# A change to a kernel

A Trainium2 kernel in Tile. Each change is traced through the code before it is run; then its result is given, and at the end why.

## The inputs

From the reference program:

~~~python
D_MODEL = 1024
BATCH = 1
SEQ = 256
DEPTH = 2
CHUNK = 64
WINDOW = 128
WIN_CHUNKS = WINDOW // CHUNK
BAND = (WIN_CHUNKS + 1) * CHUNK
HEAD_DIM = 64
ATTN_WIDTH = D_MODEL // 2
N_Q_HEADS = ATTN_WIDTH // HEAD_DIM
N_KV_HEADS = N_Q_HEADS // 4
KV_WIDTH = N_KV_HEADS * HEAD_DIM
LRU_WIDTH = D_MODEL
LRU_BLOCKS = 16
LRU_BLOCK = LRU_WIDTH // LRU_BLOCKS
CONV_WIDTH = 4
LRU_C = 8.0
N_MEM = 256
MEM_HEADS = 4
MEM_WIDTH = D_MODEL // 2
MEM_HEAD_DIM = MEM_WIDTH // MEM_HEADS
N_BRANCH = 3
D_FF = 11 * D_MODEL // 4
EPS = 1e-6
IN_WIDTH = ATTN_WIDTH + 2 * KV_WIDTH + 2 * LRU_WIDTH + MEM_WIDTH + N_BRANCH * D_MODEL
DEPTH_2 = 1
ATT_PATTERNS = ((128, 1), (512, 4), (2048, 16))
N_ATT_GROUPS = 3
HEADS_PER_GROUP = 4
ATT_HEADS = N_ATT_GROUPS * HEADS_PER_GROUP
ATT_WIDTH = ATT_HEADS * HEAD_DIM
ATT_OUT_WIDTH = HEADS_PER_GROUP * HEAD_DIM
REL_BUCKETS = 32
REL_MAX_DIST = 2048
RWKV_HEADS = 8
RWKV_HEAD_DIM = 64
RWKV_WIDTH = RWKV_HEADS * RWKV_HEAD_DIM
DECAY_LORA = 64
def setup_inputs(seed=0):
    out = dict(first_inputs(seed))
    for name, value in second_inputs(seed + 1).items():
        if name != "x":
            out[name + "_2"] = value
    return out
def setup_inputs(seed=0):
    import zlib
    import numpy as np
    out = dict(_drawn_inputs(seed))
    spreads = {}
    factors = {'attn_sinks': 3.327,
     'lru_ba': 4.538,
     'lru_bx': 3.173,
     'mem_norm': 2.995,
     'q_norm_gain_2': 8.0,
     'k_norm_gain_2': 8.0,
     'rwkv_w_up_2': 2.938,
     'rwkv_ln_b_2': 4.74,
     'b_group_router_2': 23.426,
     'rwkv_a0_2': 2.764,
     'b_expert_router_2': 3.284}
    for name, (base, spread) in spreads.items():
        noise = np.random.default_rng([zlib.crc32(name.encode()), seed]).standard_normal(out[name].shape)
        drawn = base * np.exp(spread * noise) if base else spread * noise
        out[name] = jnp.asarray(drawn.astype(out[name].dtype))
    for name, factor in factors.items():
        out[name] = (out[name] * factor).astype(out[name].dtype)
    return out
~~~

## The kernel

This version passes the check below. Parts that the changes do not touch are left out, as marked.

~~~python
import math
from contextlib import ExitStack
import numpy as np
import concourse.bass as bass, concourse.tile as tile
from concourse import mybir
F32=mybir.dt.float32; F32R=mybir.dt.float32r
AF=mybir.ActivationFunctionType; ALU=mybir.AluOpType; AX=mybir.AxisListType
PSUM=bass.MemoryType.PSUM
P=128
D=1024
def fm(a):
    return np.ascontiguousarray(np.asarray(a).reshape(-1,128).T)
def tiles(W):
    K,N=W.shape
    return W.reshape(K//128,128,N//128,128).transpose(2,0,1,3)
# ... lines 16 to 52 left out
    def add(s,name,a):
        s.at[name]=(s.n,s.n+a.shape[1]); s.n+=a.shape[1]; s.parts.append(np.ascontiguousarray(a,dtype=np.float32) if a.dtype!=np.float32 else a)
# ... lines 55 to 79 left out
    T=lambda a: np.ascontiguousarray(np.asarray(a)[0].T.reshape(8,128,256).transpose(1,0,2))
# ... lines 81 to 94 left out
class Stream:
    def __init__(s,c,dram): s.c=c; s.dram=dram; s.pos=0; s.reached=None; s.turns=None
    def begin(s,h):
        if h==0: s.raw=s.c.ring.tile([P,2048],F32,tag="ring",name="raw")
        s.c.nc.sync.dma_start(out=s.raw[:,h*1024:h*1024+1024],in_=s.dram[0][:,h*1024:h*1024+1024])
    def _load(s):
        c=s.c; nc=c.nc; i=s.pos
        if i and i%16==0:
            with c.tc.high_priority() if i>16 else ExitStack():
                s.raw=c.ring.tile([P,2048],F32,tag="ring",name="raw")
                s.ins=nc.sync.dma_start(out=s.raw,in_=s.dram[i//16]).ins
        if i%8==0:
            with c.tc.high_priority():
                s.wh=c.wsp.tile([P,1024],F32R,tag="wh",name="wh"); s.wl=c.wsp.tile([P,1024],F32R,tag="wl",name="wl")
                r=s.raw[:,(i%16)*128:(i%16)*128+1024]
                nc.scalar.copy(s.wh,r)
                e=nc.gpsimd if s.turns and s.turns[i//8%len(s.turns)] else nc.vector
                e.tensor_tensor(s.wl,r,s.wh.bitcast(F32),op=ALU.subtract)
            if s.reached: s.reached(s.wh)
    def next(s,n=1):
        s._load()
        o=(s.pos%8)*128; s.pos+=n
        return s.wh[:,o:o+128*n],s.wl[:,o:o+128*n]
W5=[P,512]
def slot(c,tag,shape=None):
    f=c.view[tag]; t=f.pop(0); f.append(t)
    return t if shape==W5 else t.rearrange("p (a b) -> p a b",a=2)
def parts(t): return [t[:,a:a+512] for a in range(0,t.shape[1],512)]
def pst(c,tag,name,shape=None): return c.where["p",tag].tile(shape or [P,2,256],F32,tag=tag,name=name,bufs=c.PT[tag])
def blk(c,tag,name,dt=F32,shape=None):
    if tag in c.view: return slot(c,tag,shape)
    return c.where["b",tag].tile(shape or [P,2,256],dt,tag=tag,name=name,bufs=c.BT[tag])
def bc(r,n=2): return r.unsqueeze(1).to_broadcast([P,n,256])
def flat(t): return t.rearrange("p a b -> p (a b)")
def mm3(c,ps,X,k,start,stop):
    nc=c.nc; XH,XL=X; wh,wl=c.st.next()
    nc.tensor.matmul(ps,wh,XH[k],start=start,stop=False)
    nc.tensor.matmul(ps,wh,XL[k],start=False,stop=False)
    nc.tensor.matmul(ps,wl,XH[k],start=False,stop=stop)
def mmc(c,ps,X,k,start,stop):
    nc=c.nc; wh,wl=c.st.next()
    nc.tensor.matmul(flat(ps),wh,X.cat(k),start=start,stop=False)
    nc.tensor.matmul(ps[:,0,:],wl,X[0][k],start=False,stop=stop)
def gemm_tile(c,K,X,name,o,tag="d"):
# ... lines 139 to 144 stand in the diff
    ps=[pst(c,"d" if j<3 else "a",name) for j in range(len(outs))]
    for k0 in range(0,8,2):
        for j in range(len(outs)):
            for k in (k0,k0+1): mmc(c,ps[j],X,k,k==0,k==7)
    for z,o in zip(ps,outs): both(c,z,o)
def gemm_pair(c,K,X,name="g",n=2,tag="d"):
    ps=pst(c,tag,name)
    for j in range(n):
        for k in range(K): mm3(c,ps[:,j,:],X,k,k==0,k==K-1)
    return ps
def gemm_first(c,X,name,n=4):
    ps=[pst(c,"d" if j<3 else "a",name)[:,0,:] for j in range(n)]
    for k0 in range(0,8,2):
        for j in range(n):
            for k in (k0,k0+1): mm3(c,ps[j],X,k,k==0,k==7)
    return ps
def gemm_last(c,K,X,name):
    ps=[pst(c,"d",name)[:,0,:] for j in range(2)]
    for j in range(2):
        for k in range(K): mm3(c,ps[j],X,k,k==0,k==K-1)
    return ps
def halves(ps,*ts):
    if isinstance(ps,list): return [(ps[i],i,1)+tuple(t[:,i,:] for t in ts) for i in range(len(ps))]
    return [(ps,0,2)+ts]
def scaled(c,t,ps,R):
    for s,i,n,o in halves(ps,t): c.nc.vector.tensor_tensor(o,s,R if n==1 else bc(R),op=ALU.mult)
def add_out(c,t,ps,x,R):
    v=c.nc.vector
    for s,i,n,o,xi in halves(ps,t,x):
        if R is None: v.scalar_tensor_tensor(o,s,0.5,xi,op0=ALU.mult,op1=ALU.add)
        else:
            v.scalar_tensor_tensor(o,s,0.5,R if n==1 else bc(R),op0=ALU.mult,op1=ALU.mult)
            v.tensor_tensor(o,xi,o,op=ALU.add)
C4=[P,2,2,256]
def split_cat(c,x,tag):
    t=blk(c,tag,"hl",F32R,C4)
    c.nc.scalar.copy(t[:,:,0,:],x)
# ... lines 182 to 193 left out
def add_tile(c,t,x,R):
    v=c.nc.vector
    if R is None: v.scalar_tensor_tensor(t,t,0.5,x,op0=ALU.mult,op1=ALU.add)
# ... lines 197 to 199 left out
def split_scaled(c,xs,g,tag):
    nc=c.nc
    H=[];L=[]
    for j,x in enumerate(xs):
        h=blk(c,tag,"xh",F32R); lo=blk(c,tag,"xl",F32R)
        for i in range(2):
            k=2*j+i
            nc.scalar.activation(h[:,i,:],x[:,i,:],AF.Copy,scale=g[:,k:k+1])
            nc.vector.scalar_tensor_tensor(lo[:,i,:],x[:,i,:],g[:,k:k+1],h[:,i,:].bitcast(F32),op0=ALU.mult,op1=ALU.subtract)
        H.append(h);L.append(lo)
    return FMt(H),FMt(L)
def split(c,x,tag):
    nc=c.nc
    h=blk(c,tag,"h",F32R); lo=blk(c,tag,"l",F32R)
    nc.scalar.copy(h,x)
    nc.vector.tensor_tensor(lo,x,h.bitcast(F32),op=ALU.subtract)
    return h,lo
def row_scale(c,xs,eps=1e-6,spread=True):
# ... lines 218 to 226 left out
    ps=pst(c,"r","psn")
# ... lines 228 to 237 left out
    Rb=c.sm.tile([P,256],F32,tag="rb",name="rb",bufs=2)
    nc.vector.tensor_copy(Rb,ps[:,1,:])
    return Rb,rt
def ffn(c,xs,g):
    nc=c.nc
    X=scaled_cat(c,xs,g); Rb,_=row_scale(c,xs)
    T=[]
    for p in range(11):
        t=blk(c,"t","t"); u=blk(c,"t","u")
        if p==0: gemm_begin(c,X,"g",[z[:,i,:] for z in (t,u) for i in range(2)])
        else:
            for i in range(2): gemm_tile(c,8,X,"g",t[:,i,:],"da"[i])
        nc.vector.tensor_tensor(t,t,bc(Rb),op=ALU.mult)
        nc.scalar.activation(t,t,AF.Silu)
        if p:
            for i in range(2): gemm_tile(c,8,X,"u",u[:,i,:],"da"[i])
        nc.vector.tensor_tensor(t,t,u,op=ALU.mult)
        T.append(split_cat(c,t,"hid"))
    X=Cat(T)
    ys=[]
    for p in range(4):
        t=xblk(c)
        for i in range(2):
            gemm_tile(c,22,X,"d",t[:,i,:]); add_tile(c,t[:,i,:],xs[p][:,i,:],Rb)
# ... lines 262 to 278 left out
    T=lambda n: c.kl.tile([P,16],F32,name=n)
# ... lines 280 to 293 left out
def mem_kv(c,l,ins):
# ... lines 295 to 298 left out
    if l==0:
        Rb,rt=row_scale(c,mem)
        c.Rmb=c.kl.tile([P,256],F32,name="Rmb"); nc.vector.tensor_copy(c.Rmb,Rb)
        c.rmt=c.kl.tile([P,2],F32,name="rmt"); nc.vector.tensor_copy(c.rmt,rt)
    X=split_scaled(c,mem,vec(c,('mem_norm',l)),"lru")
    ks=[]
    for p in range(2):
        ps=gemm_pair(c,8,X,"mk")
        k=blk(c,"kv","mk"); scaled(c,k,ps,c.Rmb); ks.append(k)
    ps=[pst(c,"d",f"mv{t}",W5) for t in range(2)]
# ... lines 309 to 316 left out
    for t in range(2):
        v=blk(c,"kv","mv",F32,W5)
        nc.vector.tensor_scalar(v,ps[t],c.rmt[:,t:t+1],None,op0=ALU.mult); vs.append(v)
    return FMt(ks),vs
def lru_gates(c,l,xr,bd):
# ... lines 322 to 324 left out
    for p in range(4):
        o=blk(c,"lru","xc")
        for i in range(2):
            k=2*p+i; x=xr[p]
# ... lines 329 to 332 left out
    hs=[]; ba=vec(c,('lru_ba',l)); bx=vec(c,('lru_bx',l)); A=[];U=[];M=[]
    for p in range(4):
# ... lines 335 to 351 left out
        A.append(tr);U.append(tg);M.append(mu)
    one=c.sm.tile([P,1],F32,tag="one",name="one",bufs=1)
    v.tensor_scalar(one,M[3][:,0,0:1],0.0,1.0,op0=ALU.mult,op1=ALU.add)
    for mu in M: nc.scalar.activation(mu,mu,AF.Sqrt,bias=one)
    for a,tg,mu in zip(A,U,M):
# ... lines 357 to 361 left out
def win_attention(c,l,q,k,vT):
# ... lines 363 to 374 left out
        ps=pst(c,"a","ws",W5)
# ... lines 376 to 392 left out
    for ip in range(2):
        po=pst(c,"a","wo")
# ... lines 395 to 405 left out
                nc.tensor.matmul(po[sl,ii,:],vtok[:,0,sl],T[:,0:256],start=True,stop=False)
                nc.tensor.matmul(po[sl,ii,128:256],vtok[:,1,sl],T[:,256:384],start=False,stop=True)
        out.append(split(c,po,"at"))
    return FMt([o[0] for o in out]),FMt([o[1] for o in out])
def mem_attention(c,cq,kv):
    nc=c.nc; v=nc.vector
    k,vs=kv; sc=128.0**-0.5
    den=c.sm.tile([P,4,2],F32,tag="mden",name="mden",bufs=1)
    nm=c.sm.tile([P,4,2],F32,tag="mnm",name="mnm",bufs=1)
    out=[]
    for hp in range(2):
        po=pst(c,"a","mo")
        for hh in range(2):
            h=2*hp+hh
            ps=pst(c,"a","ms")
            for b in range(2):
                nc.tensor.matmul(ps[:,b,:],cq[h][:,b*128:b*128+128],k[h],start=True,stop=True)
            v.tensor_reduce(nm[:,h,:],ps,AX.X,ALU.max)
            v.tensor_scalar(nm[:,h,:],nm[:,h,:],-sc,None,op0=ALU.mult)
            s=blk(c,"at","s")
            for b in range(2):
                nc.scalar.activation(s[:,b,:],ps[:,b,:],AF.Exp,scale=sc,bias=nm[:,h,b:b+1],accum_out=den[:,h,b:b+1])
            v.reciprocal(den[:,h,:],den[:,h,:])
            for b in range(2):
                v.tensor_scalar(s[:,b,:],s[:,b,:],den[:,h,b:b+1],None,op0=ALU.mult)
            pt=pst(c,"a","mpt",[P,2,2,128])
            for kb in range(2):
                for b in range(2): nc.tensor.transpose(pt[:,kb,b,:],s[:,b,kb*128:kb*128+128],c.ident)
            T=blk(c,"at","mT"); nc.scalar.copy(T.rearrange("p a b -> p (a b)"),pt.rearrange("p a b c -> p (a b c)"))
            for kb in range(2):
                nc.tensor.matmul(po[:,hh,:],vs[kb][:,h*128:h*128+128],T[:,kb,:],start=(kb==0),stop=(kb==1))
        out.append(split(c,po,"at"))
    return FMt([o[0] for o in out]),FMt([o[1] for o in out])
def mixer(c,l,xs,ins):
    nc=c.nc; v=nc.vector
    X=scaled_cat(c,xs,vec(c,('mix_norm',l))); Rb,_=row_scale(c,xs)
# ... lines 442 to 461 stand in the diff
        y=blk(c,"g","y")
        for i in range(2): gemm_tile(c,8,X,"yr",y[:,i,:])
        v.tensor_tensor(y,y,bc(Rb),op=ALU.mult)
        z=blk(c,"t","z"); nc.scalar.activation(z,y,AF.Square)
        v.scalar_tensor_tensor(z,z,1/0.044715,y,op0=ALU.add,op1=ALU.mult)
        nc.scalar.activation(z,z,AF.Tanh,scale=0.044715*float(np.sqrt(2/np.pi)))
        v.scalar_tensor_tensor(z,z,1.0,y,op0=ALU.add,op1=ALU.mult)
        v.scalar_tensor_tensor(z,z,0.5,hs[p],op0=ALU.mult,op1=ALU.mult)
        LH.append(split_cat(c,z,"hid"))
    lr=Cat(LH)
    gb=vec(c,('gate_bias',l))
    gt=[]; gtt={}; GT=(0,1,2,3,4,4,5,5,0,1,2,3)
    for p in range(12):
        m=GT[p]
        if m not in gtt: gtt[m]=[blk(c,"hid","gt",F32,C4),0]
        t=gtt[m][0][:,gtt[m][1]]; gtt[m][1]+=1
        for i in range(2): gemm_tile(c,8,X,"gt",t[:,i,:])
        v.tensor_tensor(t,t,bc(Rb),op=ALU.mult)
        for i in range(2): nc.scalar.activation(t[:,i,:],t[:,i,:],AF.Tanh,scale=0.5,bias=gb[:,2*p+i:2*p+i+1])
        gt.append(t)
    MH=[]
# ... lines 483 to 489 stand in the diff
            m=g
        MH.append(split_cat(c,m,"hid"))
    return out_products(c,Cat(MH),xs,[xblk(c) for p in range(4)])
def out_products(c,M,xs,ts):
    gemm_begin(c,M,"wo",[t[:,i,:] for t in ts[:2] for i in range(2)])
    for p in range(4):
        for i in range(2):
            if p>1: gemm_tile(c,8,M,"wo",ts[p][:,i,:])
            add_tile(c,ts[p][:,i,:],xs[p][:,i,:],None)
    return ts
CB={"X":4,"t":4,"n":3}; CP={"d":3}
LB={"hid":11,"g":8,"lru":12,"at":9,"kv":4}; LP={"a":3,"r":2}
NX=6; NRING=2; NW=3
def pools(c,ex):
    tc=c.tc
    c.where={}; c.BT={}; c.PT={}
    c.kp=ex.enter_context(tc.tile_pool(name="kp",bufs=1))
    c.xp=ex.enter_context(tc.tile_pool(name="xp",bufs=1,reuse_waits="tile"))
    c.ep=ex.enter_context(tc.tile_pool(name="ep",bufs=1,reuse_waits="tile"))
    c.view={"x":parts(c.xp.tile([P,2048],F32,tag="xa",name="xa"))+parts(c.xp.tile([P,1024],F32,tag="xb",name="xb"))}
    c.ring=ex.enter_context(tc.tile_pool(name="ring",bufs=NRING))
    c.dr=ex.enter_context(tc.tile_pool(name="dr",bufs=1,space=bass.MemoryType.DRAM))
def phase(c,ex,name,BT,PT):
    tc=c.tc
    c.sm=ex.enter_context(tc.tile_pool(name="sm"+name,bufs=2,reuse_waits="tile"))
    c.kl=ex.enter_context(tc.tile_pool(name="kl"+name,bufs=1,reuse_waits="tile"))
    if BT: blocks(c,ex,name,BT)
    if PT: banks(c,ex,name,PT)
def banks(c,ex,name,PT):
    c.PT.update(PT)
    p=ex.enter_context(c.tc.tile_pool(name="ps"+name,bufs=1,space=PSUM,reuse_waits="tile"))
    for t in PT: c.where["p",t]=p
def blocks(c,ex,name,BT,side="left"):
    c.BT.update(BT)
    b=ex.enter_context(c.tc.tile_pool(name="blk"+name,bufs=1,side=side,reuse_waits="tile"))
    for t in BT: c.where["b",t]=b
def xblk(c,name="x",shape=None): return slot(c,"x",shape)
def layers(c,ins):
# ... lines 528 to 535 left out
    for l in range(c.nl):
# ... lines 537 to 540 left out
        c.kv=mem_kv(c,l,ins)
# ... lines 542 to 546 left out
    I=lambda n: np.asarray(inp[n+'_2'][0])
# ... lines 548 to 572 left out
    I=lambda n: np.asarray(inp[n+'_2'])
# ... lines 574 to 584 left out
    same=(s//32==t//32)
# ... lines 586 to 595 left out
RB={"rw":20,"hc":1}; AB={"A0":1,"A1":1,"A2":1,"A3":1}; HP={"r":3,"a":2}
# ... lines 597 to 605 left out
    ps=pst(c,"r","psn")
# ... lines 607 to 624 left out
    return R[1],R[0],r[:,2:4]
def hyb_consts(c,ins):
    nc=c.nc; v=nc.vector
    c.hc=blk(c,"hc","hc",F32,[P,1026]); nc.scalar.dma_start(out=c.hc,in_=ins['hc'])
    c.H={n:c.hc[:,a:b] for n,(a,b) in HC.items()}
    T=lambda n,w: c.kp.tile([P,w],F32,name=n)
    c.gfg1=T("gfg1",8); v.tensor_tensor(c.gfg1,vec(c,'final_norm'),vec(c,'norm1'),op=ALU.mult)
    c.omu=T("omu",15); v.tensor_scalar(c.omu,vec(c,'mu'),-1.0,1.0,op0=ALU.mult,op1=ALU.add)
    c.hw0=T("hw0",4); v.tensor_scalar(c.hw0,vec(c,'w0'),0.5,None,op0=ALU.mult)
    c.ha0=T("ha0",4); v.tensor_scalar(c.ha0,vec(c,'a0'),0.5,None,op0=ALU.mult)
    c.ka2=vec(c,'k_a')
    c.oka=T("oka",4); v.tensor_scalar(c.oka,c.ka2,-1.0,1.0,op0=ALU.mult,op1=ALU.add)
    c.qkg=T("qkg",3); v.scalar_tensor_tensor(c.qkg,vec(c,'qg'),0.125,vec(c,'kg'),op0=ALU.mult,op1=ALU.mult)
    c.mh16=T("mh16",16); v.memset(c.mh16,-0.5)
def bias_rows_out(c,ins):
    nc=c.nc
    a=blk(c,"t","btab",F32,W5); o=blk(c,"t","boh",F32,W5)
    nc.scalar.dma_start(out=a[:32,:12],in_=ins['btab']); nc.scalar.dma_start(out=a[32:35,:12],in_=ins['sel'])
    nc.scalar.dma_start(out=o[:35,:384],in_=ins['boh'])
    ps=pst(c,"r","psb",W5)
    nc.tensor.matmul(ps[:12,:384],a[:35,:12],o[:35,:384],start=True,stop=True)
    r=blk(c,"t","brow",F32,W5); nc.scalar.copy(r[:12,:384],ps[:12,:384])
    d=c.dr.tile([P,12,384],F32,name="dbias")
    e=c.dr.tile([1,12,384],F32,name="drow")
    nc.scalar.dma_start(out=e.rearrange("a h u -> h (a u)"),in_=r[:12,:384])
    nc.scalar.dma_start(out=d.rearrange("q h u -> q (h u)"),in_=e.rearrange("a h u -> a (h u)").to_broadcast([P,12*384]))
    return d
def bias_block(c,d,j):
    b=blk(c,"bias","bias")
    src=bass.AP(tensor=d.tensor,offset=d.offset+127+2*j*384,ap=[[12*384-1,128],[384,2],[1,256]])
    c.nc.scalar.dma_start(out=b,in_=src)
    return b
def rwkv(c,X,Rb,lw,gu,gu2,ins):
    nc=c.nc; v=nc.vector; H=c.H
    B=lambda n,shape=None: blk(c,"rw",n,F32,shape)
    T=lambda n,shape=None: blk(c,"t",n,F32,shape)
    B8=lambda n: c.r8.tile([P,4,4,128],F32,tag="u",name=n)
# ... lines 662 to 677 stand in the diff
        v.tensor_scalar(t,t,0.5,0.5,op0=ALU.mult,op1=ALU.add)
    ld=[];ta=[];gg=[]; bk=B8("bk")
    cD=-0.5*math.exp(-0.5)
    for p in range(2):
        ps=pst(c,"r","lo"); t=B("ld")
        for i in range(2):
            k=2*p+i; sl=slice(k*128,k*128+128)
            nc.tensor.matmul(ps[:,i,:],lw[:64,sl],lo[:64,0,:],start=True,stop=True)
            nc.scalar.activation(t[:,i,:],ps[:,i,:],AF.Tanh,scale=0.5,bias=c.hw0[:,k:k+1])
        v.tensor_scalar(t,t,cD,cD,op0=ALU.mult,op1=ALU.add); ld.append(t)
        ps=pst(c,"r","lo"); t=part(bk,p)
        for i in range(2):
            k=2*p+i; sl=slice(k*128,k*128+128)
            nc.tensor.matmul(ps[:,i,:],lw[64:128,sl],lo[64:128,0,:],start=True,stop=True)
            nc.scalar.activation(t[:,i,:],ps[:,i,:],AF.Tanh,scale=0.5,bias=c.ha0[:,k:k+1])
        v.tensor_scalar(t,t,0.5,0.5,op0=ALU.mult,op1=ALU.add); ta.append(t)
        ps=pst(c,"r","lo"); t=B("gg")
        for i in range(2):
            k=2*p+i; sl=slice(k*128,k*128+128)
            nc.tensor.matmul(ps[:,i,:],gu[:,sl],lo[:,1,:],start=True,stop=False)
            nc.tensor.matmul(ps[:,i,:],gu2[:32,sl],lo2[:32,0,:],start=False,stop=True)
        nc.scalar.copy(t,ps); gg.append(t)
    Pc=[];iP=[]; r8=B8("cv")
    for p in range(2):
        cs=part(r8,p); v.tensor_tensor_scan(flat(cs),H['rs'],flat(ld[p]),0.0,op0=ALU.mult,op1=ALU.add)
        nc.scalar.activation(ld[p],cs,AF.Exp); nc.scalar.activation(cs,cs,AF.Exp,scale=-1.0)
        Pc.append(ld[p]); iP.append(cs)
    pe=c.sm.tile([P,8,4],F32,tag="pe",name="pe",bufs=1)
    for p in range(2):
        v.tensor_copy(pe[:,:,2*p:2*p+2].rearrange("p n i -> p i n"),Pc[p][:,:,31::32])
    kkc=vec(c,'k_k'); k=[]
    rs=c.sm.tile([P,2,2,4],F32,tag="krs",name="krs",bufs=1)
    for p in range(2):
        k.append(mix(7+2*p,tag="a",o=part(bk,2+p)))
        ps=pst(c,"r","kss",W5)
        sq=T("ksq")
        for i in range(2): nc.scalar.activation(sq[:,i,:],k[p][:,i,:],AF.Square,scale=kkc[:,2*p+i:2*p+i+1])
# ... lines 715 to 721 left out
    r=[mix(3+2*p) for p in range(2)]; vv=[mix(11+2*p,o=part(r8,2+p)) for p in range(2)]
# ... lines 723 to 726 left out
        ps=pst(c,"r","kb")
# ... lines 728 to 747 left out
    def tok(get,put,by=None):
        for g in range(2):
            ps=pst(c,"r","tk",W5)
            for i in range(4):
                a=get(i)[:,g*128:g*128+128]; b=ps[:,i*128:i*128+128]
                if by is None: nc.tensor.transpose(b,a,c.ident)
# ... lines 754 to 761 left out
        ps=pst(c,"r","bo")
# ... lines 763 to 769 left out
    L=c.u8.tile([P,16,128],F32,tag="big",name="LT")
    RB={};ZI={};OV=[]; r8=B8("RB")
# ... lines 772 to 800 left out
    bt=[];kt=[]
    tok(lambda i: be[i//2][:,i%2,:],keep(bt,"bt")); tok(lambda i: ka[i//2][:,i%2,:],keep(kt,"kt"))
# ... lines 803 to 806 left out
    TT=c.u8.tile([P,16,128],F32,tag="big",name="TT"); nc.gpsimd.memset(TT,0.0)
# ... lines 808 to 818 left out
    yield
    YZ={}; bk=B8("YZ")
    for g in range(2):
        for j in range(2):
# ... lines 823 to 825 left out
            if not (g and j): yield
    c.un.free("LT")
    S=[None]; WC=[]; Qs={}
    def step(m):
        g,b=m//4,m%4; rows=slice(b*32,b*32+32)
        ps=pst(c,"r","wc",[P,2,4,64])
        for i in range(4):
            for j in range(2):
                h=2*i+j; hf=slice(j*64,j*64+64); cs=slice(h*64,h*64+64); y=YZ[g,j]
                if m: nc.tensor.matmul(ps[hf,0,i,:],y[rows,i,64:128],bt[g][rows,cs],start=True,stop=True)
                nc.tensor.matmul(ps[hf,1,i,:],kt[g][rows,cs],vt[g][rows,cs],start=True,stop=False)
# ... lines 837 to 849 left out
    on=[]
    rv=c.sm.tile([P,2,8],F32,tag="grv",name="grv",bufs=1)
    def reads(g):
        ps=pst(c,"r","qt",[P,4,128]); t=B("QT",[P,4,128]); tk=slice(g*128,g*128+128)
# ... lines 854 to 857 left out
            ps=pst(c,"r","ry",[P,4,64])
            for i in range(4): nc.tensor.matmul(ps[:,i,:],RB[g,j][:,i,:],YZ[g,j][:,i,0:64],start=True,stop=True)
            v.tensor_tensor(OV[g][:,j],OV[g][:,j],ps,op=ALU.add)
        Qs[g]=t
    def outputs(g):
        Q=Qs[g]
        o=OV[g]; sq=B("osq",[P,2,4,64]); o2=B("o2",[P,4,2,64])
        for j in range(2):
            ps=pst(c,"r","oo",[P,4,64]); hf=slice(j*64,j*64+64)
            if g==0: v.memset(ps[0:32],0.0)
            for b in range(g==0,4):
                for i in range(4):
                    nc.tensor.matmul(ps[b*32:b*32+32,i,:],Q[hf,i,b*32:b*32+32],S[4*g+b][hf,i,:],start=True,stop=True)
            v.tensor_tensor(o[:,j],o[:,j],ps,op=ALU.add)
            w=rv[:,g,4*j:4*j+4]
            nc.scalar.activation(sq[:,j].rearrange("p a b -> p (a b)"),o[:,j].rearrange("p a b -> p (a b)"),AF.Square)
            v.tensor_reduce(w,sq[:,j],AX.X,ALU.add)
            v.tensor_scalar(w,w,1/64,64e-5,op0=ALU.mult,op1=ALU.add)
            nc.gpsimd.tensor_tensor(w,w,c.mh16[:,:4],op=ALU.pow)
        for j in range(2): v.tensor_tensor(o2[:,:,j,:],o[:,j],rv[:,g,4*j:4*j+4].unsqueeze(2).to_broadcast([P,4,64]),op=ALU.mult)
        on.append(o2)
    for x in ((step,0),(step,1),(step,2),(advance,1),(step,3),(advance,2),(reads,0),(step,4),(advance,3),(outputs,0),(reads,1),(step,5),(advance,4),(step,6),(advance,5),(advance,6),(outputs,1)):
        x[0](x[1])
        if x==(reads,1): c.un.free("RB")
        if x==(step,6): c.un.free("YZ")
        yield
    OH=[];OL=[]
    for p in range(2):
        ps=pst(c,"r","ot")
        for i in range(2):
            for g in range(2):
                nc.tensor.transpose(ps[:,i,g*128:g*128+128],on[g][:,2*p+i].rearrange("p a b -> p (a b)"),c.ident)
        o=B("of"); v.tensor_tensor(o,ps,gg[p],op=ALU.mult); v.tensor_tensor(o,o,bon[p],op=ALU.add)
        h,lo_=split(c,o,"t"); OH.append(h);OL.append(lo_)
    c.rw=FMt(OH),FMt(OL)
def hyb_attention(c,X,Rb,rt,db):
    nc=c.nc; v=nc.vector; H=c.H
# ... lines 895 to 901 stand in the diff
                for i in range(2):
                    nc.tensor.matmul(ss[:,g,2*i:2*i+2],sq[:,i,g*128:g*128+128],H['b2'],start=True,stop=True)
            v.tensor_scalar(r[:,p],ss,1/64,1e-6,op0=ALU.mult,op1=ALU.add)
            nc.gpsimd.tensor_tensor(r[:,p],r[:,p],c.mh16[:,:8].rearrange("p (a b) -> p a b",a=2),op=ALU.pow)
        return out,r
    k,rk=qk("hk")
    for p in range(3):
        e=blk(c,"T","rke").rearrange("p a (b d) -> p a b d",d=64)
        v.tensor_copy(e,rk[:,p].unsqueeze(3).to_broadcast([P,2,4,64]))
        ps=pst(c,"a","kb")
        for i in range(2):
            for g in range(2):
                nc.tensor.matmul(ps[:,i,g*128:g*128+128],e[:,g,2*i:2*i+2,:].rearrange("p a b -> p (a b)"),c.ident,start=True,stop=True)
        v.scalar_tensor_tensor(k[p],k[p],c.qkg[:,p:p+1],ps,op0=ALU.mult,op1=ALU.mult)
    q,rq=qk("hq")
    vt=[]; v2=blk(c,"hv","hvt"); c.st.turns=T2
    for n,w in ((4,512),(2,256)):
        ps=[pst(c,"d",f"hv{t}",[P,w]) for t in range(2)]
        for kk in range(8):
            wh,wl=c.st.next(n)
            for t in range(2):
                xh,xl=X[0][kk][:,t*128:t*128+128],X[1][kk][:,t*128:t*128+128]
                nc.tensor.matmul(ps[t],xh,wh,start=(kk==0),stop=False)
                nc.tensor.matmul(ps[t],xh,wl,start=False,stop=False)
                nc.tensor.matmul(ps[t],xl,wh,start=False,stop=(kk==7))
        for t in range(2):
            o=blk(c,"hv","hvt",F32,W5) if n==4 else v2[:,t,:]
            v.tensor_scalar(o,ps[t],rt[:,t:t+1],None,op0=ALU.mult); vt.append(o)
    V=lambda t,h: vt[t][:,h*64:h*64+64] if h<8 else vt[2+t][:,(h-8)*64:(h-8)*64+64]
    mx=c.sm.tile([P,4,9],F32,tag="hmx",name="hmx",bufs=1); nm=c.sm.tile([P,4,2],F32,tag="hnm",name="hnm",bufs=1)
    den=c.sm.tile([P,4,2,3],F32,tag="hden",name="hden",bufs=1); rd=c.sm.tile([P,4,2],F32,tag="hrd",name="hrd",bufs=1)
    o=c.xp.tile([P,1024],F32R,tag="xb",name="o").rearrange("p (n a b) -> p n a b",n=2,a=2); oh,ol=o[:,0],o[:,1]
    yield
    Bs={}; Ss={}; Ts={}
    def scores(j):
        jp,jj=j//2,j%2; hf=slice(jj*64,jj*64+64); S=Ss[j]=[]
        if jj==0: Bs[jp]=[bias_block(c,db,2*g+jp) for g in range(3)]
        for g in range(3):
            h=4*g+j; qt=q[h//4][hf,(h//2)%2,:]; kt=k[h//4][hf,(h//2)%2,:]
            ps=pst(c,"a","hs",W5)
            nc.tensor.matmul(ps[:,0:256],qt[:,128:256],kt,start=True,stop=True)
            nc.tensor.matmul(ps[:,256:384],qt[:,0:128],kt[:,0:128],start=True,stop=True)
# ... lines 944 to 947 left out
            S.append(s)
        m3=mx[:,j,:].rearrange("p (g a) -> p g a",a=3)
        v.tensor_reduce(nm[:,j,0:1],m3[:,:,2:3].rearrange("p g a -> p a g"),AX.X,ALU.max,negate=True)
        v.tensor_reduce(nm[:,j,1:2],m3[:,:,0:2],AX.XY,ALU.max,negate=True)
    def softmax(j):
        S=Ss[j]
        for g in range(3):
            nc.scalar.activation(S[g][:,0:256],S[g][:,0:256],AF.Exp,bias=nm[:,j,1:2],accum_out=den[:,j,1,g:g+1])
            nc.scalar.activation(S[g][:,256:384],S[g][:,256:384],AF.Exp,bias=nm[:,j,0:1],accum_out=den[:,j,0,g:g+1])
        v.tensor_reduce(rd[:,j,:],den[:,j,:,:],AX.X,ALU.add)
        v.reciprocal(rd[:,j,:],rd[:,j,:])
        for s in S:
            v.tensor_scalar(s[:,0:256],s[:,0:256],rd[:,j,1:2],None,op0=ALU.mult)
            v.tensor_scalar(s[:,256:384],s[:,256:384],rd[:,j,0:1],None,op0=ALU.mult)
    def turn(j):
        TT=Ts[j]=[]
        for s in Ss[j]:
            pt=pst(c,"a","hpt",W5)
            for d,sr in enumerate((2,0,1)): nc.tensor.transpose(pt[:,d*128:d*128+128],s[:,sr*128:sr*128+128],c.ident)
            t=blk(c,"T","hT",F32,W5); nc.scalar.copy(t[:,:384],pt[:,:384]); TT.append(t)
    def read(j):
        jp,jj=j//2,j%2; hf=slice(jj*64,jj*64+64)
        po=pst(c,"a","ho",[P,256])
        for g in range(3):
            h=4*g+j; t=Ts[j][g]
            if g<2: nc.tensor.matmul(po[hf,:],V(0,h),t[:,0:256],start=(g==0),stop=False)
            nc.tensor.matmul(po[hf,128:256],V(1,h),t[:,256:384],start=False,stop=False)
            if g==2: nc.tensor.matmul(po[hf,:],V(0,h),t[:,0:256],start=False,stop=True)
        nc.scalar.copy(oh[hf,jp,:],po[hf,:]); v.tensor_tensor(ol[hf,jp,:],po[hf,:],oh[hf,jp,:].bitcast(F32),op=ALU.subtract)
    for x in ((scores,0),(softmax,0),(scores,1),(turn,0),(softmax,1),(read,0),(scores,2),(turn,1),(softmax,2),(read,1),(scores,3),(turn,2),(softmax,3),(read,2),(turn,3),(read,3)):
        x[0](x[1])
        if x==(softmax,3): c.un.free("scores")
        yield
    c.at=FMt([oh]),FMt([ol])
def gates(c,X,Rb,gt):
    nc=c.nc
# ... lines 984 to 994 stand in the diff
    nc=c.nc; v=nc.vector
    gf=vec(c,'final_norm'); c.st.turns=T1
    X=scaled_cat(c,xs,c.gfg1)
    Rf,Rb,rt=final_scale(c,xs,gf)
    x1=[]
    for p in range(4):
        t=xs[p]
        for i in range(2): v.scalar_tensor_tensor(t[:,i,:],xs[p][:,i,:],gf[:,2*p+i:2*p+i+1],Rf,op0=ALU.mult,op1=ALU.mult)
        x1.append(t)
    lu=c.u8.tile([P,4,512],F32,tag="g0",name="lu"); lw,gu,gu2=[lu[:,i,:] for i in range(3)]
    nc.scalar.dma_start(out=lw,in_=ins['lw']); nc.scalar.dma_start(out=gu,in_=ins['gu'][:128]); nc.scalar.dma_start(out=gu2[:32],in_=ins['gu'][128:160])
    db=c.db
    rw=rwkv(c,X,Rb,lw,gu,gu2,ins); next(rw)
    at=hyb_attention(c,X,Rb,rt,db); next(at)
    gt=[]; gg=gates(c,X,Rb,gt)
    parts={'r':rw,'a':at,'g':gg}; end={'r':rwk,'a':att,'g':lambda: None}
    for x in ORDER+'a'*99+'r'*99+'g'*99:
        if x in parts and next(parts[x],1): parts.pop(x); end[x]()
    return x1,gt
def hybrid_out(c,xs):
    nc=c.nc; v=nc.vector; x1,gt=xs
    at,rw=c.at,c.rw
    MH=[]
    for b,(K,Y) in enumerate(((2,at),(4,rw))):
        for p in range(4):
            ps=gemm_pair(c,K,Y,"br"); g=gt[b*4+p]
            v.scalar_tensor_tensor(g,g,1.0,ps,op0=ALU.add,op1=ALU.mult)
            if b:
# ... lines 1023 to 1035 stand in the diff
    I=lambda n: np.asarray(inp[n+'_2'][0])
    wr=np.concatenate([I('w_group_router'),I('w_expert_router')],1)
    v.add('rb',rows(np.concatenate([I('b_group_router'),I('b_expert_router')])))
    wr=np.ascontiguousarray(wr.reshape(8,128,36).transpose(1,0,2))
    s=np.arange(128)
    tri=(s[:,None]<s[None]).astype(np.float32)
    c4=np.broadcast_to((99-np.arange(8)).astype(np.float32),(128,8))
    io=np.broadcast_to(np.where(np.arange(CAP)<THR,np.arange(CAP)+1,-7).astype(np.float32),(128,CAP))
    g=I('w_expert_gate').reshape(8,4,2,4,128,512); u=I('w_expert_up').reshape(8,4,2,4,128,512)
    d=I('w_expert_down').reshape(8,4,4,128,2,512)
    we=np.empty((8,3,2,4,128,2048),np.float32)
    for m,a in enumerate((g,u)): we[:,m]=a.transpose(0,2,1,4,3,5).reshape(8,2,4,128,2048)
    we[:,2]=d.transpose(0,4,1,3,2,5).reshape(8,2,4,128,2048)
    return {'wr':wr,'mc':np.ascontiguousarray(np.concatenate([tri,c4,io],1)),'we':we}
def moe_consts(c,ins):
    nc=c.nc
    c.wr=c.kp.tile([P,8,36],F32,name="wr"); nc.sync.dma_start(out=c.wr,in_=ins['wr'])
    nc.vector.tensor_tensor(c.wr,c.wr,vec(c,'norm2').unsqueeze(2).to_broadcast([P,8,36]),op=ALU.mult)
    c.mc=c.kp.tile([P,136+CAP],F32,name="mc"); nc.sync.dma_start(out=c.mc,in_=ins['mc'])
INORDER=mybir.DependencyInfo(mybir.DependencyClass.NoSync,mybir.DependencyReason.DATA)
class Units:
    def __init__(s,c,ex,ins): c.un=s; s.c=c; s.ex=ex; s.ins=ins; s.i=0; s.got=[]; s.two=[]; s.at=[]; s.big=None; s.gap=[]; s.prev=None; s.once=[]
    def pool(s,name,bufs=1): return s.ex.enter_context(s.c.tc.tile_pool(name=name,bufs=bufs,reuse_waits="tile")),"u"
    def add(s,*p):
        s.at.append(p)
    def load(s,after=None):
        c=s.c; nc=c.nc; i=s.i; s.i+=1; first=i<len(s.at)
        kept=[p for p in s.at if not any(p is o for o in s.once)]; n=i if first else (i-len(s.at))%len(kept); p=s.at[i] if first else kept[n]; again=i==len(s.at)
        w=s.ins['we'][i//24,i%24//8,i%8//4,i%4]; last=i>=176 and i%8>3; H=(0,1024)
        def tile(x,n):
            b=c.BT.get(x[1])
            return x[0].tile([P,n],F32,tag=x[1],name="unit",**({"bufs":b} if b else {}))
        with c.tc.high_priority():
            if again:
                q=s.big; z=[[(q[k],w[:,k*512:k*512+512])] for k in range(4)]
            elif len(p)==4:
                q=[tile(x,512) for x in p]; z=[[(q[k],w[:,k*512:k*512+512])] for k in range(4)]
                if after is not None:
                    for x in q: nc.gpsimd.tensor_copy(x[:1,:1],after[:1,:1].bitcast(F32))
            else:
                if len(p)==1: r=tile(p[0],2048); t=[r[:,a:a+1024] for a in H]; z=[[(r,w)]]
                else: t=[tile(x,1024) for x in p]; z=None
                if after is not None:
                    for x in ([r] if z else t): nc.gpsimd.tensor_copy(x[:1,:1],after[:1,:1].bitcast(F32))
                if z is None or last: z=[[(x,w[:,a:a+1024])] for x,a in zip(t,H)]
                q=[x[:,a:a+512] for x in t for a in (0,512)]
                if n==0: s.big=q
            if last:
                s.two.append([sum(z[:len(z)//2],[]),sum(z[len(z)//2:],[])])
                z=[sum(x,[]) for x in zip(*s.two)] if i%4==3 else []
                if i%4==3: s.two=[]
            for x in z:
                for d,src in x:
                    k=nc.sync.dma_start(out=d,in_=src).ins
                    b=s.prev if not first else c.st.ins if i==0 else None
                    if b is not None: c.tc.add_manual_dep(k,b.name,INORDER)
                    s.prev=k
        return q
    def ahead(s,n,after=None):
        for _ in range(n): s.got.append(s.load(after))
    def more(s,*p): s.add(*p); s.ahead(1)
    def free(s,name):
        c=s.c; A=lambda t: (c.where["b",t],t)
        if name=="LT": s.more((c.u8,"big"))
        if name=="scores": s.more(A("A0")); s.more(A("A1"))
        if name in ("RB","YZ"): s.more((c.r8,"u"))
        if name=="at": s.more(A("A2")); s.gap.append(0)
        if name=="rw":
            s.rest=[s.pool(f"u{i}") for i in range(NRW)]; s.gap.append(0)
        if len(s.gap)==2:
# ... lines 1106 to 1113 stand in the diff
                k=st.pos//8-end+len(PACE)
                if k>=0: s.ahead(PACE[k],w)
            c.st.reached=reached
    def next(s): return s.got.pop(0) if s.got else s.load()
def onehot(c,m,o):
    b=c.W[0].rearrange("p (o t a b) -> p o t a b",o=2,t=2,a=8)[:,o%2]
    for t in range(2):
        m.last=c.nc.vector.tensor_tensor(b[:,t],m.q[:,t,8*o:8*o+8].unsqueeze(2).to_broadcast([P,8,CAP]),m.io.unsqueeze(1).to_broadcast([P,8,CAP]),op=ALU.is_equal).ins
    return [b[:,t].rearrange("p a b -> p (a b)") for t in range(2)]
def route(c,xs,ins):
    nc=c.nc; v=nc.vector; m=Ctx()
    tri=c.mc[:,:128]; c8=c.mc[:,128:136]; m.io=c.mc[:,136:]
    K=lambda n,*s: c.kp.tile([P,2]+list(s),F32,name="m"+n)
    pl=[pst(c,"a","rl",[P,36]) for t in range(2)]; pn=[pst(c,"r","psn",[P,1]) for t in range(2)]
    m.H=[]; X=[]
    for p,x in enumerate(xs):
        sq=blk(c,"n","sq")
        if p<3: nc.scalar.activation(sq,x,AF.Square)
        else:
            for i in range(2): nc.scalar.activation(sq[:,i,:],x[:,i,:],AF.Square)
        if p==0: ac=sq
        elif p<3: nc.gpsimd.tensor_tensor(ac,ac,sq,op=ALU.add)
        for i in range(2):
            k=2*p+i
            for t in range(2): nc.tensor.matmul(pl[t],x[:,i,t*128:t*128+128],c.wr[:,k,:],start=(k==0),stop=(k==7))
        if p==2: nc.gpsimd.tensor_tensor(ac[:,0,:],ac[:,0,:],ac[:,1,:],op=ALU.add)
        if p==3:
            for i,z in enumerate((ac[:,0,:],sq[:,0,:],sq[:,1,:])):
                for t in range(2): nc.tensor.matmul(pn[t],z[:,t*128:t*128+128],c.ones[:,:1],start=(i==0),stop=(i==2))
        if p%2==0: h=blk(c,"X","H",F32,[P,4,256])
        m.H+=[h[:,p%2*2:p%2*2+2,:]]; X.append(x)
    for p,x in enumerate(X):
        ps=pst(c,"r","ht")
        for t in range(2):
            for i in range(2): nc.tensor.transpose(ps[:,t,i*128:i*128+128],x[:,i,t*128:t*128+128],c.ident)
        nc.scalar.copy(m.H[p],ps)
    c.W=[c.wsp.tile([P,1024],F32R if i==0 else F32,tag="wl" if i else "wh",name=f"W{i}") for i in range(4)]
    ar=blk(c,"n","route",F32,W5); at=[0]
    def T(n,*s):
        w=2*int(np.prod(s)); b=at[0]; at[0]+=w; o=ar[:,b:b+w]; assert b+w<=512
        return o if not s else o.rearrange("p (t a) -> p t a",t=2) if len(s)==1 else o.rearrange("p (t a b) -> p t a b",t=2,a=s[0])
    rt=K("rt"); m.rt=rt
# ... lines 1156 to 1173 left out
    A=K("A",4,8); v.tensor_tensor(A,w1,w2,op=ALU.add); v.tensor_tensor(A,A,b8(goh),op=ALU.mult)
# ... lines 1175 to 1178 left out
    q=K("q",32); m.q=q
    v.scalar_tensor_tensor(q,pp,1.0,A,op0=ALU.add,op1=ALU.mult)
    m.OH=onehot(c,m,0)
    with c.tc.issue_after(m.last): gate_values(c,m,T,K,el,gl,f1,f2,w1,w2,gm,goh,b8,rt)
    return m
def gate_values(c,m,T,K,el,gl,f1,f2,w1,w2,gm,goh,b8,rt):
# ... lines 1185 to 1201 left out
    sm=T("sm"); v.tensor_tensor(sm,pr1,pr2,op=ALU.add); v.reciprocal(sm,sm)
# ... lines 1203 to 1205 left out
    G=K("G",32); g4=G.rearrange("p t (g e) -> p t g e",g=4)
    v.tensor_tensor(g4,w1,w2,op=ALU.add); v.tensor_tensor(g4,g4,b8(goh),op=ALU.mult); m.G=G
    m.G5=K("G5",8,5); v.tensor_copy(m.G5[:,:,:,0:4],G.rearrange("p t (r e) -> p t r e",e=4)); v.tensor_copy(m.G5[:,:,:,4:5],rt.unsqueeze(2).unsqueeze(3).to_broadcast([P,2,8,1]))
# ... lines 1209 to 1213 left out
    ps=pst(c,"a","fx",W5); nc.tensor.transpose(ps[:1,:128],fx[:,0:1],c.ident)
    v.tensor_reduce(fx[:1,1:2],ps[:1,:128],AX.X,ALU.max)
    m.fi=c.kp.tile([1,1],mybir.dt.int32,name="fi"); v.tensor_scalar(m.fi,fx[:1,1:2],THR+0.5,None,op0=ALU.is_ge)
def moe(c,m,ins,out):
    nc=c.nc; v=nc.vector
    q=m.q; G5=m.G5; rt=m.rt; g32=vec(c,'norm2'); io=m.io; acc=[]; H=m.H; mt=m
    def overflow(acc):
        over=nc.values_load(mt.fi,min_val=0,max_val=1)
        c.view["x"]=parts(c.xp.tile([P,2048],F32,tag="xa",name="oxa"))
        with c.tc.If(over>0):
# ... lines 1224 to 1232 left out
            with c.tc.For_i(0,8,1) as r:
                ge=c.sm.tile([P,2,1,4],F32,tag="oge",name="oge",bufs=1)
                nc.sync.dma_start(out=ge,in_=mt.dG[:,:,bass.ds(r,1),:])
                for e in range(4):
                    hs=[]
                    gu=[[None]*2,[None]*2]
                    for m in range(2):
                        for t in range(2): gu[m][t]=pst(c,"d" if t else "y","ogu",[P,512])
                        for h in range(2):
                            w=c.ring.tile([P,2048],F32,tag="ring",name="raw"); nc.sync.dma_start(out=w,in_=ins['we'][bass.ds(r,1),m,h,e].rearrange("a p n -> p (a n)"))
# ... lines 1243 to 1252 left out
                    for n in range(2):
                        w=c.ring.tile([P,2048],F32,tag="ring",name="raw"); nc.sync.dma_start(out=w,in_=ins['we'][bass.ds(r,1),2,n,e].rearrange("a p n -> p (a n)"))
# ... lines 1255 to 1267 left out
    for o in range(4):
        if o<3: after=onehot(c,mt,o+1)
        for j in range(2):
            qd=2*o+j; cs=slice(j*128,j*128+128)
            gu=[]
            def half(m):
                ps=pst(c,"d","gu",[P,512])
                for h in range(2):
                    W=[c.un.next() for e in range(4)]
# ... lines 1277 to 1298 left out
            for n in range(2):
                y=pst(c,"y","y",[P,512])
                W=[c.un.next() for e in range(4)]
# ... lines 1302 to 1329 left out
def body(tc,v,ins,out,dbg=None):
    with ExitStack() as ex:
# ... lines 1332 to 1339 left out
        c.u8=ex.enter_context(tc.tile_pool(name="u8",bufs=1,reuse_waits="tile"))
# ... lines 1341 to 1343 left out
        rw=ExitStack(); blocks(c,rw,"rw",RB)
        blocks(c,ex,"at",AB,"right")
        A=sum([parts(blk(c,f"A{i}",f"A{i}",F32,[P,2048])) for i in range(4)],[])
        c.view.update(qk=A[:6],bias=A[6:8]+A[11:12],hv=A[8:11],T=A[12:])
        def att(): u.free("at")
        def rwk(): rw.close(); u.free("rw")
# ... lines 1350 to 1354 left out
def kernel(**inputs):
# ... lines 1356 to 1360 left out
    ins={k:nc.dram_tensor("in_"+k,a.shape,mybir.dt.from_np(a.dtype),kind="ExternalInput").ap() for k,a in h.items()}
# ... lines 1362 to 1366 left out
~~~

## The check

Each version is built for the chip and then run in the instruction-level simulator with its race detector on. The run must end, and the outputs must be finite and agree with the reference within bounds. A version can fail by a data race, a semaphore race, a deadlock, NaN or inf, wrong values, a read of memory that it has not written, or a refusal by the build. The simulator fills memory that was never written with NaN and refuses most reads of bytes that still belong to an earlier tile. Tile gives a tile its slot at its first write; tiles of one tag take their slots in the order in which the code first writes them, while other ready work may be reordered; a deadlock over slots is found when the kernel is built.

## Change 1, to the kernel above

~~~diff
--- before.py
+++ after.py
@@ -139,6 +139,8 @@
     ps=pst(c,tag,name)
     for k in range(K): mmc(c,ps,X,k,k==0,k==K-1)
     both(c,ps,o)
+def pair_of(c,X,name,t):
+    for i in range(2): gemm_tile(c,8,X,name,t[:,i,:])
 def both(c,ps,o):
     c.nc.scalar.copy(o,ps[:,1,:]); c.nc.vector.tensor_tensor(o,ps[:,0,:],o,op=ALU.add)
 def gemm_begin(c,X,name,outs):
@@ -442,20 +444,21 @@
     bd=[]
     for j in range(4):
         b=blk(c,"lru","bd",F32,W5); nc.scalar.dma_start(out=b,in_=ins['bd'][l][:,j*512:j*512+512]); bd.append(b)
-    xr=[]
-    w=gemm_first(c,X,"xr")
+    xr=[blk(c,"g","xr") for p in range(4)]
+    gemm_begin(c,X,"xr",[t[:,i,:] for t in xr[:2] for i in range(2)])
     for p in range(4):
-        ps=gemm_pair(c,8,X,"xr",tag="da"[p==2]) if p>1 else w[2*p:2*p+2]
-        t=blk(c,"g","xr"); scaled(c,t,ps,Rb); xr.append(t)
+        if p>1:
+            for i in range(2): gemm_tile(c,8,X,"xr",xr[p][:,i,:],"da"[p==2])
+        v.tensor_tensor(xr[p],xr[p],bc(Rb),op=ALU.mult)
     hs=lru_gates(c,l,xr,bd)
     q=[]
     for p in range(2):
-        ps=gemm_pair(c,8,X,"q"); t=blk(c,"g","q"); v.scalar_tensor_tensor(t,ps,0.125,bc(Rb),op0=ALU.mult,op1=ALU.mult); q.append(t)
-    ps=gemm_pair(c,8,X,"kv"); kt=blk(c,"g","kv"); scaled(c,kt,ps,Rb)
+        t=blk(c,"g","q"); pair_of(c,X,"q",t); v.scalar_tensor_tensor(t,t,0.125,bc(Rb),op0=ALU.mult,op1=ALU.mult); q.append(t)
+    kt=blk(c,"g","kv"); pair_of(c,X,"kv",kt); v.tensor_tensor(kt,kt,bc(Rb),op=ALU.mult)
     at=win_attention(c,l,FMt(q),kt[:,0,:],kt[:,1,:])
     cq=[]
     for p in range(2):
-        ps=gemm_pair(c,8,X,"cq"); t=blk(c,"g","cq"); scaled(c,t,ps,Rb); cq.append(t)
+        t=blk(c,"g","cq"); pair_of(c,X,"cq",t); v.tensor_tensor(t,t,bc(Rb),op=ALU.mult); cq.append(t)
     me=mem_attention(c,FMt(cq),c.kv)
     LH=[]
     for p in range(4):
@@ -483,7 +486,8 @@
     for p in range(4):
         m=None
         for b,(K,Y) in enumerate(((4,at),(4,me),(8,lr))):
-            ps=gemm_pair(c,K,Y,"br")
+            if b<2: ps=gemm_pair(c,K,Y,"br")
+            else: ps=blk(c,"t","br"); pair_of(c,Y,"br",ps)
             g=gt[(0,2,1)[b]*4+p]
             v.scalar_tensor_tensor(g,g,1.0,ps,op0=ALU.add,op1=ALU.mult)
             if m is not None: v.tensor_tensor(g,g,m,op=ALU.add)
@@ -662,16 +666,17 @@
     part=lambda t,i: t[:,i].rearrange("p a b -> p (a b)").rearrange("p (a b) -> p a b",a=2)
     mu=vec(c,'mu')
     def mix(j,n=2,ps=None,tag="d",o=None):
-        t=T("pf")
-        if ps: scaled(c,t,ps,Rb)
-        else:
-            ps=gemm_pair(c,8,X,"rw",n,tag); v.tensor_tensor(t[:,:n,:],ps[:,:n,:],bc(Rb,n),op=ALU.mult)
+        t=ps
+        if t is None:
+            t=T("pf")
+            for i in range(n): gemm_tile(c,8,X,"rw",t[:,i,:],tag)
+        v.tensor_tensor(t[:,:n,:],t[:,:n,:],bc(Rb,n),op=ALU.mult)
         if o is None: o=B("pm")
         for i in range(n):
             nc.scalar.activation(o[:,i,:],t[:,i,:],AF.Copy,scale=c.omu[:,j+i:j+i+1])
             v.scalar_tensor_tensor(o[:,i,1:],t[:,i,:255],mu[:,j+i:j+i+1],o[:,i,1:],op0=ALU.mult,op1=ALU.add)
         return o
-    w=gemm_first(c,X,"rw",3); lo=mix(0,2,w[:2]); lo2=mix(2,1,w[2:3])
+    w=[T("pf") for i in range(2)]; gemm_begin(c,X,"rw",[w[0][:,0,:],w[0][:,1,:],w[1][:,0,:]]); lo=mix(0,2,w[0]); lo2=mix(2,1,w[1])
     nc.scalar.activation(lo[:64,0,:],lo[:64,0,:],AF.Tanh)
     for t in (lo[:,1,:],lo2[:32,0,:]):
         nc.scalar.activation(t,t,AF.Tanh,scale=0.5)
@@ -895,7 +900,7 @@
     def qk(name):
         out=[]; r=c.sm.tile([P,3,2,4],F32,tag="qrs"+name,name="qrs",bufs=1)
         for p in range(3):
-            ps=gemm_pair(c,8,X,name); t=blk(c,"qk",name); scaled(c,t,ps,Rb); out.append(t)
+            t=blk(c,"qk",name); pair_of(c,X,name,t); v.tensor_tensor(t,t,bc(Rb),op=ALU.mult); out.append(t)
             sq=blk(c,"n","sq"); nc.scalar.activation(sq,t,AF.Square)
             ss=pst(c,"a","qss",[P,2,4])
             for g in range(2):
@@ -984,11 +989,11 @@
     for p in range(8):
         if p%4==0: g8=c.u8.tile([P,4,2,256],F32,tag=f"g{p//4}",name="gt")
         if p==NP: c.st.turns=None
-        ps=pst(c,"d","gt")
+        t=g8[:,p%4]
         for j in range(2):
-            for k in range(8): mm3(c,ps[:,j,:],X,k,k==0,k==7)
+            gemm_tile(c,8,X,"gt",t[:,j,:])
             if j==0: yield
-        t=g8[:,p%4]; scaled(c,t,ps,Rb)
+        nc.vector.tensor_tensor(t,t,bc(Rb),op=ALU.mult)
         nc.scalar.activation(t,t,AF.Tanh,scale=0.5); gt.append(t)
         yield
 def hybrid_in(c,xs,ins,att,rwk):
@@ -1023,13 +1028,16 @@
                 v.tensor_tensor(g,g,gt[p],op=ALU.add)
                 MH.append(split_cat(c,g,"X"))
     M=Cat(MH)
-    w=gemm_first(c,M,"wo")
+    o=[blk(c,"t","wo") for p in range(4)]
+    gemm_begin(c,M,"wo",[t[:,i,:] for t in o[:2] for i in range(2)])
     for p in range(4):
-        ps=w[2*p:2*p+2] if p<2 else gemm_last(c,8,M,"wo") if p==3 else gemm_pair(c,8,M,"wo")
-        t=x1[p]; add_out(c,t,ps,t,None); yield t
+        if p>1: pair_of(c,M,"wo",o[p])
+        t=x1[p]
+        for i in range(2): nc.vector.scalar_tensor_tensor(t[:,i,:],o[p][:,i,:],0.5,t[:,i,:],op0=ALU.mult,op1=ALU.add)
+        yield t
 MP={"y":2,"a":3}
 NRW=6
-PACE=[0, 0, 0, 0, 1, 2, 0, 0, 0, 0, 0, 0, 1, 1, 1, 0, 0, 1, 0, 0, 0, 4, 2, 0]
+PACE=[0, 0, 0, 0, 1, 2, 0, 0, 0, 0, 0, 0, 1, 1, 1, 0, 0, 1, 0, 0, 0, 3, 1, 0]
 CAP=32
 THR=CAP
 def host_moe(v,inp):
@@ -1106,8 +1114,8 @@
             s.gap=[]
             B=lambda t: [(c.where["b",t],t)]*4
             for p in [A("A3")]+s.rest: s.add(p)
+            for p in [(c.u8,"g0"),(c.u8,"g1")]+[(c.ring,"ring")]*NRING: s.add(p)
             s.add(*B("t")); s.once.append(s.at[-1])
-            for p in [(c.u8,"g0"),(c.u8,"g1")]+[(c.ring,"ring")]*NRING: s.add(p)
             s.add((c.xp,"xb"),s.pool("gap")); s.add(*[(c.wsp,"wh")]*2); s.add((c.xp,"xa")); s.add(*B("X")[:2]); s.once.append(s.at[-1])
             st=c.st; end=-(-st.dram.shape[0]*16//8)
             def reached(w):
~~~

### Trace

1. Hunks in order.
   - `pair_of` added: two `gemm_tile` calls, one PSUM tile each.
   - Mixer: xr, q, kv and cq move from `gemm_first`/`gemm_pair` to `gemm_begin`/`gemm_tile`; outputs in tag "g", PSUM "d" and "a".
   - Mixer branches: for b==2 the product goes to a new `blk(c,"t","br")`.
   - rwkv `mix`: takes an SBUF tile or fills "pf" itself; `w` is two "pf" tiles in tag "t".
   - `qk`: writes its "qk" slot through `pair_of`.
   - `gates`: writes `g8[:,p%4]` before the yield.
   - `hybrid_out`: four new "t" tiles "wo", in-place halves of x1.
   - `PACE`: 4,2 become 3,1. `Units.free`: the "t" unit moves behind g0, g1 and ring.

2. Does the weight stream keep its order? `gemm_first` runs k0, j, k in (k0,k0+1); `gemm_begin` runs the same nest. `gemm_pair` runs j outer, k inner; `pair_of` runs i outer, k inner with K=8. `gemm_last` has that order too. Each `mmc` and each `mm3` calls `c.st.next()` once. In `gates` 8 draws stand on each side of the first yield, before and after. Every weight tile meets the same product.

3. Does `mmc` get operands of the right class? It needs `X.cat(k)`. Mixer X comes from `scaled_cat`, hybrid X from `scaled_cat(c,xs,c.gfg1)`, `lr=Cat(LH)`, `M=Cat(MH)`. The FMt operands `at` and `me` keep `gemm_pair` through `if b<2`, and both branches in `hybrid_out` keep it too. Hybrid X is still read as `X[0][kk]` and `X[1][kk]` for hv, unchanged.

4. Arithmetic of `mmc` plus `both`: `flat(ps)` is 512 fp32, one 2 KiB bank, start at k=0 over both halves; `wl` times XH adds into `ps[:,0,:]`, whose bits are set by then. `both` copies half 1 to o and adds half 0. That is wh·XH + wl·XH + wh·XL, the same three terms as `mm3`. The Trainium skill's PSUM page says `first_mm` clears a whole bank per quadrant; with one group per PSUM tile, no second start hits an open partial sum. ScalarE and VectorE both read the bank, but the vector add reads the o that the scalar copy wrote, so they are ordered.

5. Operands: `v.tensor_tensor(t,t,bc(Rb))` has both inputs in SBUF, in place with equal shapes; `scalar_tensor_tensor(t,t,0.125,bc(Rb))` likewise. For `mix(2,1,w[1])`, n=1, only `w[1][:,0,:]` was written, and only `t[:,:1,:]` is scaled and read. `lo` reads w[0], both halves written by outs 0 and 1. `gemm_begin` with three outs takes "d" three times, which fits `CP={"d":3}`. `if ps` became an `is None` test, so no truth value of a tile is taken.

6. PSUM counts. Mixer `gemm_begin` with four outs takes d,d,d,a, as `gemm_first` did. xr p=2 uses `"da"[True]`="a", p=3 "d". Each `gemm_tile` tile is released by its own `both`, so no cycle forms: fewer tiles are held than by `gemm_last`, which held two. In `route`, `pl` holds "a" slots while `pair_of` for p=2,3 uses "d".

7. Tag "t" in the mixer: 4 slots; "br" is written, read by one vector op and dropped, one per p. The next p's "br" need not wait for that op, since the tag has 4 slots. It closes.

8. `gates`: the first write of g0 moves before the yield. Tag "g0" was `lu`, whose readers (lw, gu, gu2 matmuls in the lo part) stand before the first yield of `rwkv`; `next(rw)` runs before `gates` advances. So the release of lu depends on no later gate work.

9. `hybrid_out`: four "wo" tiles in "t", 4 slots. Earlier holders: OH and OL from `split(c,o,"t")`, four tiles, all slots. Their last readers are the b=1 `gemm_pair` products. The wo products need M, which needs those, so the four slots come free before the first `both`. The stage then fits exactly.

10. Who else takes "t"? The unit `s.add(*B("t"))` takes all four slots and is read only in `moe`. If it were loaded before the wo tiles, o would wait on moe and moe on o: a slot deadlock. Count. Seven units precede: one in `ep`, LT, RB, A0, A1, YZ, A2 (indices 0–6). Then A3=7, rest=8–13 (NRW=6), g0=14, g1=15, ring=16,17, t=18. The new PACE sums 1+2+1+1+1+1+3+1 = 11, but `reached` is set only after the last gate draw, at k=8, so its entries at k=4 and k=5 never run and `ahead` loads 8 units, 7..14. Index 18 is not reached while the stream runs. With the old PACE `ahead` would load 7..16, so it would not be reached either.

11. Do ring units now come too early for the stream's raw tiles? Old: k=21 loads 11..14 (the last three of rest, then t), k=22 loads 15 and 16 (g0, g1). New: cumulative up to k=17 is 4, indices 7..10; k=21 loads 11,12,13 (the last three of rest), k=22 loads 14 (g0). The ring units are loaded only in `moe` in both. Slot order of "ring" among raws and units is identical. g0 comes at k=22 as before; g1, at k=22 before, now comes in `moe`.

12. Are g0 and g1 safe? The gate tiles are read in `hybrid_out`'s branch products; the units wait on those reads, which depend on no unit. The `INORDER` chain on the DMAs, which links each to the one before only from the second pass on, keeps its shape: g0, g1, ring.

13. Bookkeeping: `s.once.append(s.at[-1])` still follows `s.add(*B("t"))` directly, so the tuple excluded by identity is the t one. `kept` retains the sequence A3, rest, g0, g1, ring, and its length; only the first pass sees t at another place. `s.big` is from n==0, unaffected. t, then xb, are loaded inside `moe`, after wo's reads are written in program order. Whether the left-out moe lines use "t" is not visible; 4-slot first writes in order give no printed cycle.

14. `qk`: six slots A[:6] for three k and three q; each is written by `pair_of`, scaled, then squared. Same lifetimes. The yielded x1 halves are both written before `yield t`.

15. Forecast: the riskiest new access is the first write of the "wo" tiles against the "t" unit. It is closed by `ahead` stopping at index 14 and t at index 18. No race, stale read or value fault appears in the printed lines; a pass is expected, with some doubt left for the omitted moe lines.

Verdict before the run: it passes the check (chance of passing: 85 in 100).

### Result

The version passed the check. It also gave the right result on a Trainium2 chip.

## Why change 1 passed

A near version deadlocked:

~~~text
DeadlockException: Deadlock detected!
Tile unit_15703 (needed by I-15704, InstDMACopy from kernel.py::1097) is waiting for a slot of tag 'xa' of pool 'xp' (bufs=1); all of that tag's slots are held by xa_64.
Tile wo_15173 (needed by I-15392, InstTensorCopy from kernel.py::145) is waiting for a slot of tag 't' of pool 'blkc' (bufs=4); all of that tag's slots are held by unit_15364, unit_15365, unit_15366, unit_15367.
If the tiles on a line above must be live at the same time, raise bufs= for their tag or give some of them another tag.
  line 1371, in kernel: with tile.TileContext(nc,schedule_with_timeline_sim=True) as tc:
~~~

From that version to this one:

~~~diff
--- before.py
+++ after.py
@@ -1038,5 +1038,5 @@
 MP={"y":2,"a":3}
 NRW=6
-PACE=[0, 0, 0, 0, 1, 2, 0, 0, 0, 0, 0, 0, 1, 1, 1, 0, 0, 1, 0, 0, 0, 4, 2, 0]
+PACE=[0, 0, 0, 0, 1, 2, 0, 0, 0, 0, 0, 0, 1, 1, 1, 0, 0, 1, 0, 0, 0, 3, 1, 0]
 CAP=32
 THR=CAP
@@ -1115,6 +1115,6 @@
             B=lambda t: [(c.where["b",t],t)]*4
             for p in [A("A3")]+s.rest: s.add(p)
+            for p in [(c.u8,"g0"),(c.u8,"g1")]+[(c.ring,"ring")]*NRING: s.add(p)
             s.add(*B("t")); s.once.append(s.at[-1])
-            for p in [(c.u8,"g0"),(c.u8,"g1")]+[(c.ring,"ring")]*NRING: s.add(p)
             s.add((c.xp,"xb"),s.pool("gap")); s.add(*[(c.wsp,"wh")]*2); s.add((c.xp,"xa")); s.add(*B("X")[:2]); s.once.append(s.at[-1])
             st=c.st; end=-(-st.dram.shape[0]*16//8)
~~~

The weakest place is tag "t". `o=[blk(c,"t","wo") for p in range(4)]` needs its fourth slot at the first write, in `both` of the last `pair_of`. The wo stage draws the stream's last 64 weight tiles, 8 groups of 8, with one `PACE` entry per group. They are k=16 to 23 if the stream fills its last 16-tile row, and k=15 to 22 if that row is half padding; the length of the stream is not printed. The last `pair_of` therefore begins at k=22 or at k=21, and `o[3]` is first written only after its first group. The message favours k=21: only 28 numbers lie between `unit_15364` and the waiting copy `I-15392`.

In the near version `s.add(*B("t"))` stood at unit 14. `reached` first runs at k=9, and the entries from there up to k=20 load units 7 to 10, so k=21 loads units 11 to 14 while `o[3]` is unwritten. Its four tiles take all slots. The message shows this: `wo_15173`, most likely `o[3]`, waits with all four slots held by `unit_15364` to `unit_15367`. Those are read in `moe`, which needs the x1 that `o[3]` completes.

Now g0, g1 and the two ring units come first, t is unit 18, and `ahead` stops at unit 14. The t unit is first written from `moe`, after the code has written and read every wo tile. The rule comes from the stated slot order and the message. The earlier kernel could keep t at 14: its wo products went from PSUM through `add_out`, and its last "t" holders were read before k=16. Reorder and smaller `PACE` were run only together.

The trace in hindsight. The forecast was right. Step 10 decided it: it named the unit/wo slot cycle, counted seven earlier units, placed t at 18 and had the loads end at 14; the recount agrees. Step 11's split of k=21 and k=22 also holds: units 11 to 13, then g0. Step 10 did not place k=21 against the wo stage's draws, which shows that it comes before the first write of the fourth wo tile. Step 13 left open whether unprinted `moe` lines use "t", and step 15 kept that doubt; the clean build settles that no slot cycle arises there. The chip run gave the right result, so nothing remains open there for that run.

To carry over. When new tiles move into a tag that a prefetcher also claims, count the prefetch units against the pace table and check that the claiming unit's first write comes after the first write of the last new tile.
